# A change to a kernel

A Trainium2 kernel in Tile for eight cores. Each change is traced through the code before it is run; then its result is given, and at the end why.

## The inputs

From the reference program:

~~~python
D_MODEL = 1024
BATCH = 1
SEQ = 256
DEPTH = 2
N_META = 16
CHUNK = 128
PAD = CHUNK
ROPE_THETA = 10000.0
EPS = 1e-6
LB_FLOOR = 1e-30
RET_HEADS = 4
RET_DK = 128
RET_DV = 256
HG_HEADS = 8
HG_DK = 128
HG_DV = 128
DA_HEADS = 8
DA_DH = 64
DA_DV = 2 * DA_DH
N_BRANCH = 3
BRANCH_WIDTH = 1024
D_FF = 2816
CONV_W = 3
Q_BLOCK = 128
MASK_VALUE = -1e30
RET_QK_W = RET_HEADS * RET_DK
RET_V_W = RET_HEADS * RET_DV
HG_K_W = HG_HEADS * HG_DK
HG_V_W = HG_HEADS * HG_DV
DA_QK_W = DA_HEADS * 2 * DA_DH
DA_V_W = DA_HEADS * DA_DV
IN_SPLITS = (RET_QK_W, RET_QK_W, RET_V_W, RET_V_W, HG_K_W, HG_K_W, HG_V_W, HG_V_W, DA_QK_W, DA_QK_W, DA_V_W, N_BRANCH * D_MODEL)
IN_WIDTH = sum(IN_SPLITS)
F32 = jnp.float32
kernel_name = 'hybrid_retention_hgrn2_diffattn_block'
_drawn_inputs = setup_float32
def setup_float32(seed: int = 0) -> dict:
    key = jax.random.key(0)
    ks = jax.random.split(key, 16)
    def nrm(k, shape, scale):
        return jax.random.normal(k, shape, F32) * scale
    return {
        'x': nrm(ks[0], (BATCH, SEQ, D_MODEL), 1.0),
        'meta': nrm(ks[1], (N_META, D_MODEL), 1.0),
        'norm_mix_g': 1.0 + nrm(ks[2], (DEPTH, D_MODEL), 0.02),
        'w_in': nrm(ks[3], (DEPTH, D_MODEL, IN_WIDTH), D_MODEL ** -0.5),
        'w_branch': nrm(ks[4], (DEPTH, N_BRANCH, BRANCH_WIDTH, D_MODEL), BRANCH_WIDTH ** -0.5),
        'w_out': nrm(ks[5], (DEPTH, D_MODEL, D_MODEL), D_MODEL ** -0.5),
        'hg_lb': nrm(ks[6], (DEPTH, HG_K_W), 0.1),
        'da_lambda': nrm(ks[7], (DEPTH, 4, DA_DH), 0.1),
        'da_subln_g': 1.0 + nrm(ks[8], (DEPTH, DA_DV), 0.02),
        'norm_ffn_g': 1.0 + nrm(ks[9], (DEPTH, D_MODEL), 0.02),
        'w_ffn_in': nrm(ks[10], (DEPTH, D_MODEL, 2 * D_FF), D_MODEL ** -0.5),
        'ffn_conv_w': nrm(ks[11], (DEPTH, CONV_W, 2 * D_FF), CONV_W ** -0.5),
        'ffn_conv_b': nrm(ks[12], (DEPTH, 2 * D_FF), 0.01),
        'w_ffn_out': nrm(ks[13], (DEPTH, D_FF, D_MODEL), D_FF ** -0.5),
        'norm_final_g': 1.0 + nrm(ks[14], (D_MODEL,), 0.02),
    }
def setup_float32(seed=0):
    import zlib
    import numpy as np
    out = dict(_drawn_inputs(seed))
    spreads = {}
    factors = {'da_subln_g': 4.753,
     'norm_ffn_g': 2.723,
     'ffn_conv_b': 5.683,
     'norm_final_g': 8.311,
     'hg_lb': 8.0}
    for name, (base, spread) in spreads.items():
        noise = np.random.default_rng([zlib.crc32(name.encode()), seed]).standard_normal(out[name].shape)
        drawn = base * np.exp(spread * noise) if base else spread * noise
        out[name] = __import__('jax').numpy.asarray(drawn.astype(out[name].dtype))
    for name, factor in factors.items():
        out[name] = (out[name] * factor).astype(out[name].dtype)
    return out
def setup_inputs():
    return {k: jnp.asarray(v).astype(jnp.bfloat16) for k, v in setup_float32(0).items()}
~~~

## The kernel

This version passes the check below. Parts that the changes do not touch are left out, as marked.

~~~python
import contextlib
import math
import numpy as np
import concourse.bass as bass
from concourse import mybir
T = 272
NM = 16
TILES = [(0, 128), (128, 128), (256, 16)]
LEV = [1, 2, 4, 8, 16, 32, 64, 128, 256]
AX = ("core_a", "core_b", "hbm")
BF = mybir.dt.bfloat16
F32 = mybir.dt.float32
AF = mybir.ActivationFunctionType
OP = mybir.AluOpType
AXL = mybir.AxisListType
def input_shard_spec():
    return {
        "w_branch": (None, None, None, AX),
        "w_out": (None, None, AX),
        "w_ffn_out": (None, None, AX),
        "hg_lb": (None, AX),
    }
def _constants():
# ... lines 24 to 51 left out
    mats = np.stack([ident, perm(128), perm(64), causal], 1).astype(bf)
# ... lines 53 to 60 left out
    hm = np.tile(m, (4, 1, 1)).astype(bf)
# ... lines 62 to 74 left out
    def __init__(self, rec, kind, shape, dt, name):
        self.rec, self.kind, self.shape, self.dt, self.name = rec, kind, shape, dt, name
        self.real = None
        self.log = []
        self.uses = 0
        self.slot = None
    def __getitem__(self, idx):
        return View(self, (("idx", idx),), _box(self.shape, idx))
class View:
    def __init__(self, buf, chain, box):
        self.buf, self.chain, self.box = buf, chain, box
    def __getitem__(self, idx):
        return View(self.buf, self.chain + (("idx", idx),), self.box)
    def _m(self, name, *a, **k):
        return View(self.buf, self.chain + ((name, a, k),), self.box)
    def rearrange(self, *a, **k):
        return self._m("rearrange", *a, **k)
    def unsqueeze(self, *a, **k):
        return self._m("unsqueeze", *a, **k)
    def broadcast_to(self, *a, **k):
        return self._m("broadcast_to", *a, **k)
    def real(self):
        x = self.buf.real
        for c in self.chain:
            x = x[c[1]] if c[0] == "idx" else getattr(x, c[0])(*c[1], **c[2])
        return x
# ... lines 101 to 113 left out
def _hit(a, b):
    return all(x[0] < y[1] and y[0] < x[1] for x, y in zip(a, b))
def _res(x):
    return x.real() if isinstance(x, View) else x
class Op:
    __slots__ = ("alts", "preds", "succs", "bufs", "prio", "fin", "n", "lat", "bias", "dma", "pre", "pace")
WR = ("out", "accum_out")
class Rec:
    def __init__(self, engines, cap, filler):
        self.eng, self.cap, self.filler = engines, cap, filler
        self.ops, self.group = [], None
        self.slots = {}
    def buf(self, kind, shape, dt, name):
        return Buf(self, kind, list(shape), dt, name)
    def op(self, alts, reads, writes, lat=60, bias=0):
        o = Op()
        o.dma, o.pre, o.pace = 0, 0, False
        o.alts, o.preds, o.succs, o.bufs, o.n, o.lat, o.bias = alts, set(), [], set(), len(self.ops), lat, bias
        for wr, vs in ((False, reads), (True, writes)):
            for v in vs:
                if not isinstance(v, View):
                    continue
                for p, box, pw in v.buf.log:
                    if (pw or wr) and p is not o and _hit(box, v.box):
                        o.preds.add(p)
        for wr, vs in ((False, reads), (True, writes)):
            for v in vs:
                if isinstance(v, View):
                    v.buf.log.append((o, v.box, wr))
                    o.bufs.add(v.buf)
        for b in o.bufs:
            b.uses += 1
        self.ops.append(o)
        return o
    def dma_op(self, eng, run, reads, writes, cost, bias, issue=420, pre=1100):
        o = self.op([(eng, issue, run)], reads, writes, lat=pre + cost + 300, bias=bias)
        o.dma, o.pre, o.pace = cost, pre, eng == "SY" and cost > 500
        return o
    def _split(self, a, kw):
        r, w = [], []
        for i, x in enumerate(a):
            (w if i == 0 else r).append(x)
        for k, x in kw.items():
            (w if k in WR else r).append(x)
        return r, w
# ... lines 159 to 182 left out
    def begin(self):
        self.group = []
    def end(self):
        g, self.group = self.group, None
        r, w, c = [], [], 0
        for spec, meth, a, kw, cost in g:
            r1, w1 = self._split(a, kw)
            r += r1
            w += w1
            c += cost
        def run():
            for spec, meth, a, kw, cost in g:
                i = self._issue(spec, meth, a, kw)
            return i
        self.op([(g[0][0], c, run)], r, w)
    def plan(self, quiet=()):
        ops, cap = self.ops, self.cap
# ... lines 200 to 211 left out
        dma, end = 0.0, 0.0
# ... lines 213 to 293 left out
    def emit(self, plan, alloc, pace):
        pools = {k: [alloc(k, i) for i in range(n)] for k, n in self.cap.items()}
        last = {}
        for o, e, fn, nf, slots, after in plan:
            for b, i in slots:
                t = pools[b.kind][i]
                b.real = t[b.dt] if isinstance(t, dict) else t
            if nf:
                self.filler(nf)
            inst = fn()
            last[o] = inst
            if after is not None and last.get(after) is not None:
                pace(inst, last[after])
def kernel(tc, ins, outs):
    nc = tc.nc
    cos_sin_h, mats_h, hm_h, dec_h = _constants()
    cs_d = nc.inline_tensor(cos_sin_h, name="cs_c")
    mats_d = nc.inline_tensor(mats_h, name="mats_c")
    hm_d = nc.inline_tensor(hm_h, name="hm_c")
    dec_d = nc.inline_tensor(dec_h, name="dec_c")
    groups = [list(range(8))]
    with contextlib.ExitStack() as es:
        cp = es.enter_context(tc.sbuf_pool(name="const", bufs=1))
        pp = es.enter_context(tc.psum_pool(name="ps", bufs=1))
        pid = nc.sync.partition_id()
        nc.scalar.preload_act_table_set("natural_log_exp_and_others")
        NPS, NTF, NTB = 7, 12, 15
        fil = pp.tile([128, 512], F32, name="fil")
        fil_src = cp.tile([128, 512], BF, name="fil_src")
        nc.vector.memset(fil_src[:], 0.0)
        def filler(n):
            for _ in range(n):
                nc.tensor.matmul(fil[:, 0:T], lhsT=fil_src[:, 0:128], rhs=fil_src[:, 0:T], start=True, stop=True)
        R = Rec({"PE": nc.tensor, "V": nc.vector, "S": nc.scalar, "G": nc.gpsimd, "SY": nc.sync},
                {"ps": NPS, "tf": NTF, "tb": NTB}, filler)
        def alloc(kind, i):
            if kind == "ps":
                t = pp.tile([128, 512], F32, name=f"ps{i}")
                return {F32: t, BF: t[:].bitcast(BF)}
            return cp.tile([128, T], F32 if kind == "tf" else BF, name=f"{kind}{i}")
        def D(shape, dt, name):
            b = R.buf(None, shape, dt, name)
            b.real = cp.tile(list(shape), dt, name=name)
            return b
        def tf():
            return R.buf("tf", (128, T), F32, "tf")
        def tb():
            return R.buf("tb", (128, T), BF, "tb")
        def ps(dt=F32):
            return R.buf("ps", (128, 512 if dt == F32 else 1024), dt, "ps")
        def tt(out, a, b, op, n=T, fast=False, eng="V"):
            c = (70 + (0.52 if fast else 1.04) * n, 90 + 2.1 * n)
            R(eng, "tensor_tensor", out=out, in0=a, in1=b, op=op, cost=tuple(c[0] if x == "V" else c[1] for x in eng.split("|")))
        def ts(out, a, s1, op0, s2=None, op1=None, n=T, eng="V"):
            kw = dict(out=out, in0=a, scalar1=s1, scalar2=s2, op0=op0)
            if op1 is not None:
                kw["op1"] = op1
            R(eng, "tensor_scalar", cost=tuple(70 + 0.52 * n if x == "V" else 120 + 2.7 * n for x in eng.split("|")), **kw)
        def stt(out, a, s, b, op0, op1, n=T):
            R("V", "scalar_tensor_tensor", out=out, in0=a, scalar=s, in1=b, op0=op0, op1=op1, cost=80 + 1.04 * n)
        def act(out, a, f, n=T, **kw):
            R("S", "activation", out, a, f, cost=100 + 0.83 * n + 90 * len(kw), **kw)
        def copy(out, a, n=T, eng="V|S"):
            R(eng, "copy", out=out, in_=a, cost=tuple(70 + 1.04 * n if x == "V" else 100 + 0.83 * n for x in eng.split("|")))
        def mm(out, lhsT, rhs, start, stop, n=T, **kw):
            R("PE", "matmul", out, lhsT=lhsT, rhs=rhs, start=start, stop=stop, skip_group_check=True,
              cost=max(26, 0.5 * n), **kw)
        def tr(out, a, idn, n=128):
            R("PE", "transpose", out, a, idn, cost=max(30, 0.5 * n))
        def memset(x, v, eng="V", n=T):
            R(eng, "memset", x, v, cost=60 + 0.5 * n)
        def dma(out, src, cost=1500, eng="SY", bias=0):
            def run():
                return R.eng[eng].dma_start(out=_res(out), in_=_res(src() if callable(src) else src))
            R.dma_op(eng, run, [src], [out], cost, bias)
        x0, x1, x2 = (D((128, 1024), BF, f"x{i}") for i in range(3))
        mats = D((128, 4, 128), BF, "mats")
        sm = D((96, 128), BF, "sm")
# ... lines 372 to 375 left out
        cvr = D((16, 384), BF, "cvr")
        Hx = D((128, 8, T), BF, "Hx")
        hown = D((128, T), BF, "hown")
        gfin = x2
        ident, causal = mats[:, 0, :], mats[:, 3, :]
        Go = [D((128, 8, T), BF, f"go{n}") for n in range(3)]
        Gy = D((128, 8, T), BF, "gy")
        Gh1 = D((128, 8, T), BF, "gh1")
        Ga = [D((128 if i < 2 else 96, 8, T), BF, f"ga{i}") for i in range(3)]
        Gh = D((128, 8, T), BF, "gh")
        Gf = D((128, 8, 2, 128), BF, "gf")
        shared = [g.real[:] for g in (*Go, Gy, Gh1, *Ga, Gh, Gf)]
        xin = ins["x"][0]
        dma(x0[0:16, :], ins["meta"][:, :], 100, "S")
        dma(x0[16:128, :], xin[0:112, :], 700)
        dma(x1[:, :], xin[112:240, :], 800, "S")
        dma(x2[0:16, :], xin[240:256, :], 100)
        dma(mats[:], mats_d[:, :, :], 400, "S")
        memset(sm[:], 0.0)
        dma(sm[0:16, :], ins["norm_mix_g"][:, :].rearrange("l (k p) -> (l k) p", p=128), 50)
        dma(sm[16:32, :], ins["norm_ffn_g"][:, :].rearrange("l (k p) -> (l k) p", p=128), 50, "S")
        dma(sm[32:34, :], ins["hg_lb"][:, :], 50, "S")
        dma(sm[34:36, :], ins["da_subln_g"][:, :], 50, "S")
        wbuf = {}
        for nm in ("hgf", "hgq", "daq", "dak", "req", "rek", "hgg", "reg", "mg0", "mg1", "mg2"):
            wbuf[nm] = D((128, 8, 128), BF, f"w_{nm}")
        wbuf["v"] = D((128, 8, 512), BF, "w_v")
        wbuf["f"] = D((128, 2, 8, 352), BF, "w_f")
        W = [dict(wbuf) for _ in range(2)]
        for l in range(2):
# ... lines 406 to 408 left out
        def load_win(l):
            wi = ins["w_in"][l]
            def piece(dst, off):
                dma(dst, lambda: wi[:, bass.ds(off(), 128)].rearrange("(k p) n -> p k n", p=128), 1456)
            base = {"hgf": 4096, "hgq": 3072, "daq": 7168, "dak": 8192, "hgg": 6144, "reg": 2048,
                    "mg0": 10240, "mg1": 11264, "mg2": 12288}
            for nm in ("hgf", "hgq", "daq", "dak"):
                piece(W[l][nm][:], lambda b=base[nm]: pid * 128 + b)
            wv = W[l]["v"]
            piece(wv[:, :, 0:128], lambda: pid * 128 + 5120)
            piece(wv[:, :, 128:256], lambda: pid * 128 + 9216)
            piece(wv[:, :, 256:384], lambda: pid * 128 + 1024)
            piece(wv[:, :, 384:512], lambda: (pid // 2) * 256 + 1152 - (pid % 2) * 128)
            piece(W[l]["req"][:], lambda: (pid // 2) * 128)
            piece(W[l]["rek"][:], lambda: (pid // 2) * 128 + 512)
            for nm in ("hgg", "reg", "mg0", "mg1", "mg2"):
                piece(W[l][nm][:], lambda b=base[nm]: pid * 128 + b)
        def load_rest(l):
            for n in (1, 2, 0):
                dma(W[l]["b"][:, n], ins["w_branch"][l, n].rearrange("(p k) n -> p k n", k=8), 800)
            dma(W[l]["o"][:], ins["w_out"][l].rearrange("(p k) n -> p k n", k=8), 800)
            src = ins["w_ffn_out"][l].rearrange("(r c) n -> c r n", c=352)
            for i, n in ((0, 128), (1, 128), (2, 96)):
                dma(W[l]["2"][0:n, i], src[128 * i:128 * i + n], 1456 * n // 128)
        def load_wf(l):
            for h in range(2):
                dma(W[l]["f"][:, h], lambda h=h: ins["w_ffn_in"][l, :, bass.ds(pid * 352 + 2816 * h, 352)].rearrange(
                    "(k p) n -> p k n", p=128), 2200)
        load_win(0)
        dma(cs[:], cs_d[:, :, :], 900, "S")
        dma(hm[:], hm_d[:, :, :], 200, "S")
        dma(lamt[:], ins["da_lambda"][:, :, :].partition_broadcast(128), 400, "S")
        dma(dec[:], lambda: dec_d[bass.ds(pid // 2, 1)].rearrange("a p q -> (a p) q"), 400)
        memset(cvr[:], 0.0)
        for l in range(2):
            for h in range(2):
                dma(cvr[(l * 2 + h) * 3:(l * 2 + h) * 3 + 3, 0:352],
                    lambda l=l, h=h: ins["ffn_conv_w"][l, :, bass.ds(pid * 352 + 2816 * h, 352)], 50)
                dma(cvr[12 + l * 2 + h:13 + l * 2 + h, 0:352],
                    lambda l=l, h=h: ins["ffn_conv_b"][l:l + 1, bass.ds(pid * 352 + 2816 * h, 352)], 50)
        load_rest(0)
        load_wf(0)
        ones_bf = D((128, 128), BF, "ones_bf")
        memset(ones_bf[:], 1.0)
        ones_f = D((128, T), F32, "ones_f")
        memset(ones_f[:], 1.0)
        epsb = D((128, 1), F32, "epsb")
        memset(epsb[:], 1e-6)
        vt = [D((128, 512), BF, f"vt{j}") for j in range(3)]
        ret_at = D((128, 432), BF, "ret_at")
        wt = D((128, 432), BF, "wt")
        hD = D((128, 3, 128), BF, "hD")
# ... lines 461 to 474 left out
                    tr(p[:, 128 * k:128 * k + n], xt[0:n, 128 * kk:128 * kk + 128], mats[0:n, 0, 0:n])
                R.end()
                copy(Hx[:, 4 * hf:4 * hf + 4, o:o + n], p[:, 0:512].rearrange("p (k t) -> p k t", k=4)[:, :, 0:n], 4 * n)
        dma(hown[:], lambda: Hx.real[:, bass.ds(pid, 1), :].rearrange("p a t -> p (a t)"), 100)
        R.ops[-1].preds.update(p for p, b, w in Hx.log if w)
        smT = D((128, 96), F32, "smT")
        p = ps(BF)
        tr(p[:, 0:96], sm[:, :], mats[0:96, 0, 0:96])
# ... lines 483 to 505 left out
        R("V", "tensor_reduce", out=ls[:], in_=lp[:].rearrange("p a b c -> p (a b) c"), axis=AXL.X, op=OP.add, cost=340)
# ... lines 507 to 511 left out
        cvT = D((128, 3, 16), F32, "cvT")
# ... lines 513 to 519 left out
        def build_diag(l):
            for h in range(2):
                for i in range(3):
                    for j in range(3):
                        c = (l * 2 + h) * 3 + j
                        ts(dg[l][:, h * 3 + i, j, :], ident, cvT[:, i, c:c + 1], OP.mult, n=128, eng="V|G")
        coll = es.enter_context(tc.collective(replica_groups=groups, shared_outs=shared, sems=18))
        sem_it = iter(coll.sems)
        def bcast(dst, src, pat="R p f -> S p R f", cost=1547, **sizes):
            def run():
                sem = next(sem_it)
                inc = coll.remote_dma_broadcast_einops(_res(dst), _res(src), remote_sem=sem, repeat=pat,
                                                       sizes=sizes or None)
                coll.wait_inc(sem, inc, acquire=[_res(dst)])
            R.dma_op("G", run, [src], [dst], cost, 0, issue=60, pre=300)
        PERM = "R (a b) f -> S (R a) b f"
        def norm_in(H, gcol, want_col):
            Hg, sq = D_Hg, D_sq
            pss = ps()
            for k in range(8):
                ts(Hg[:, k], H[:, k], smT[:, gcol + k:gcol + k + 1], OP.mult)
            for c in range(4):
                R("S", "square", out=sq[:, 2 * c:2 * c + 2], in_=H[:, 2 * c:2 * c + 2], cost=550)
            for c in range(4):
                R.begin()
                for k in (2 * c, 2 * c + 1):
                    mm(pss[:, :T], ones_bf[:], sq[:, k], k == 0, k == 7)
                R.end()
            lnr = tf()
            act(lnr[:], pss[:, :T], AF.Ln, scale=1.0 / 1024, bias=epsb[:])
            r = D_r
            act(r[:], lnr[:], AF.Exp, scale=-0.5)
            rc = None
            if want_col:
                pc = ps()
                R.begin()
                for j, (o, n) in enumerate(TILES):
                    mm(pc[0:n, j:j + 1], r[0:1, o:o + n], ones_f[0:1, 0:1], True, True, 128)
                R.end()
                rc = D_rc
                copy(rc[:, 0:2], pc[:, 0:2], 2)
                copy(rc[0:16, 2:3], pc[0:16, 2:3], 1)
            return Hg, r, rc
        def proj(w, H):
            p = ps()
            for hf in range(2):
                R.begin()
                for k in range(4 * hf, 4 * hf + 4):
                    mm(p[:, :T], w[:, k, :], H[:, k, :], k == 0, k == 7)
                R.end()
            return p
        def nlsig(x):
            e, L = tf(), tf()
            act(e[:], x, AF.Exp, scale=-1.0)
            act(L[:], e[:], AF.Ln, bias=1.0)
            return L
        D_Hg, D_sq = D((128, 8, T), BF, "Hg"), D((128, 8, T), BF, "sq")
        D_r, D_rc = D((128, T), F32, "rstd"), D((128, 3), F32, "rcol")
        kf, hq = D((128, T), BF, "kf"), D((128, T), BF, "hq")
        csr = D((128, 4, T), BF, "csr")
        kd = D((128, T), BF, "kd")
        F = D((128, 9, T), BF, "F")
        pm_, pc_ = D((128, 2, 6, 32), F32, "pm_"), D((128, 2, 32), F32, "pc_")
        pm2 = D((16, 5, 16), F32, "pm2")
        o_hg, o_da, o_re = (D((128, T), BF, f"o{i}") for i in range(3))
        P = [D((128, 2, 256), BF, f"P{j}") for j in range(2)]
        dgm = [D((128, 2, 128), BF, f"dgm{j}") for j in range(2)]
        sml = [[D((128, 2), F32, f"sml{j}{i}") for i in range(3)] for j in range(2)]
        s2, P2, dg2 = D((48, T), F32, "s2"), D((48, T), BF, "P2"), D((48, 16), BF, "dg2")
        nm2, sl2, ri2 = (D((48, 1), F32, f"s2{i}") for i in range(3))
        qr, kr = D((128, T), BF, "qr"), D((128, T), BF, "kr")
        sgb = [D((128, T), BF, f"mg{n}_s") for n in range(3)]
        yb, h1b, h1, h2b, h2 = D((128, T), BF, "yb"), D((128, T), BF, "h1b"), D((128, T), F32, "h1"), D((128, T), BF, "h2b"), D((128, T), F32, "h2")
        ab = [D((128, T), BF, f"a{i}") for i in range(3)]
        wcol = [0, 272, 416]
        for l in range(2):
            w = W[l]
            H = Hx if l == 0 else Gh
            Hg, r, rc = norm_in(H, 8 * l, True)
            p = proj(w["hgf"], Hg)
            fl = tf()
            tt(fl[:], p[:, :T], r[:], OP.mult)
            ts(fl[:], fl[:], -43.0, OP.max)
            L = nlsig(fl[:])
# ... lines 604 to 607 left out
            R("V", "tensor_tensor_scan", out=cb[:], data0=ones_f[:], data1=lf[:], initial=0.0, op0=OP.mult, op1=OP.add, cost=620)
# ... lines 609 to 612 left out
            def roped(wname, pm, ti, outs_):
                p = proj(w[wname], Hg)
                qb = tb()
                copy(qb[:], p[:, :T])
                p2 = ps()
                mm(p2[:, :T], mats[:, pm, :], qb[:], True, True)
                t1, t2 = tb(), tb()
                tt(t1[:], qb[:], csr[:, ti], OP.mult, fast=True, eng="V|G")
                tt(t2[:], p2[:, :T], csr[:, ti + 1], OP.mult)
                for dst, lo, hi, a, b in outs_:
                    tt(dst, t1[lo:hi, a:b], t2[lo:hi, a:b], OP.add, n=b - a, fast=True)
# ... lines 624 to 626 left out
            for j, (o, n) in enumerate(TILES):
                p = ps()
                for hf in range(4):
                    R.begin()
                    for k in range(2 * hf, 2 * hf + 2):
                        mm(p[0:n, :], Hg[:, k, o:o + n], w["v"][:, k, :], k == 0, k == 7, 512)
                    R.end()
                act(vt[j][0:n, :], p[0:n, :], AF.Copy, 512, scale=rc[0:n, j:j + 1])
            for li, m in enumerate(LEV):
                Dm, E = tf(), tb()
                if m <= 64:
                    nb = T // (2 * m)
                    full = nb * 2 * m
                    def sp(x):
                        return x.rearrange("p (b h m) -> p b h m", h=2, m=m)
# ... lines 642 to 659 left out
                def pick(a, b):
                    return (kf[:, a:b], hq[:, a:b]) if v == 0 else (F[:, v - 1, a:b], F[:, v - 1, a:b])
# ... lines 662 to 674 left out
            R("V", "tensor_reduce", out=pc_[:], in_=pm_[:].rearrange("p j v q -> p j q v"), axis=AXL.X, op=OP.add, cost=470)
# ... lines 676 to 678 left out
            R("V", "tensor_reduce", out=hD[0:16, 2, 0:16], in_=pm2[:].rearrange("p v q -> p q v"), axis=AXL.X, op=OP.add, cost=150)
# ... lines 680 to 706 left out
            def sumsq(srcs):
                pss = ps()
                for i, s_ in enumerate(srcs):
                    q_ = tb()
                    act(q_[:], s_, AF.Square)
                    mm(pss[:, :T], ones_bf[:], q_[:], i == 0, i == len(srcs) - 1)
                ln = tf()
                act(ln[:], pss[:, :T], AF.Ln, scale=1.0 / (128 * len(srcs)), bias=epsb[:])
                return ln
            def gate(wname):
                p = proj(w[wname], Hg)
                g_, gc = tb(), tb()
                tt(g_[:], p[:, :T], r[:], OP.mult)
                ts(gc[:], g_[:], -43.0, OP.max)
                return g_, nlsig(gc[:])
            def gated(src, ln, gl, dst):
                g_, L = gl
                s_ = tb()
                L2 = tf()
                stt(L2[:], ln[:], 0.5, L[:], OP.mult, OP.add)
                act(s_[:], L2[:], AF.Exp, scale=-1.0)
                s3 = tb()
                tt(s3[:], s_[:], g_[:], OP.mult, fast=True)
                tt(dst, src, s3[:], OP.mult)
            ghg = gate("hgg")
            lnh = sumsq([oh[:, :T]])
            gated(oh[:, :T], lnh, ghg, o_hg[:])
            bcast(Go[1][:], o_hg[:], PERM, b=8)
            pw = ps()
            for j, (o, n) in enumerate(TILES):
                kn = o + n
# ... lines 738 to 746 left out
                    R("V", "tensor_reduce", out=nmx[:], in_=sv, axis=AXL.X, op=OP.max, negate=True, cost=80 + 2.08 * kn)
# ... lines 748 to 764 left out
                    R("V", "tensor_reduce", out=nm2[:], in_=s2[:], axis=AXL.X, op=OP.max, negate=True, cost=350)
# ... lines 766 to 778 left out
            def av(vcol, A):
                po_ = ps()
                R.begin()
                for j, (o, n) in enumerate(TILES):
                    mm(po_[:, o:T], vt[j][:, vcol:vcol + 128], A[:, wcol[j]:wcol[j] + T - o], j == 0, j == 2, T - o)
                R.end()
                return po_
            od = av(128, wt)
            lnd = sumsq([od[:, :T]])
            sd = tf()
            act(sd[:], lnd[:], AF.Exp, scale=-0.5)
            stt(o_da[:], od[:, :T], sub[:, l:l + 1], sd[:], OP.mult, OP.mult)
            bcast(Go[2][:], o_da[:], PERM, b=8)
            roped("req", 1, 0, [(qr[:], 0, 128, 0, T)])
            roped("rek", 1, 0, [(kr[:], 0, 128, 0, T)])
            psr = ps()
            R.begin()
            for j, (o, n) in enumerate(TILES):
                mm(psr[0:n, wcol[j]:wcol[j] + T - o], kr[:, o:o + n], qr[:, o:T], True, True, T - o)
            R.end()
            tt(ret_at[:, 0:416], psr[:, 0:416], dec[:, 0:416], OP.mult, 416)
            tt(ret_at[0:16, 416:432], psr[0:16, 416:432], dec[0:16, 416:432], OP.mult, 16)
            or0 = av(256, ret_at)
            or1 = av(384, ret_at)
            lnr_ = sumsq([or0[:, :T], or1[:, :T]])
            grg = gate("reg")
            gated(or0[:, :T], lnr_, grg, o_re[:])
            bcast(Go[0][:], o_re[:], PERM, b=8)
            for n in range(3):
                _, L = gate(f"mg{n}")
                act(sgb[n][:], L[:], AF.Exp, scale=-1.0)
# ... lines 810 to 826 left out
            bcast(Gy[:], yb[:], PERM, b=8)
            p = proj(w["o"], Gy)
            hprev = hown if l == 0 else h2
            tt(h1b[:], p[:, :T], hprev[:], OP.add)
            bcast(Gh1[:], h1b[:])
            tt(h1[:], p[:, :T], hprev[:], OP.add)
            if l == 0:
                build_diag(0)
                build_diag(1)
            Hf, rf, _ = norm_in(Gh1, 16 + 8 * l, False)
            for i, n in ((0, 128), (1, 128), (2, 96)):
                cps = []
                for h in range(2):
# ... lines 840 to 851 left out
                    R.end()
                    cps.append(pc)
                gx, gc, e, e2, s_, s3 = (tf() for _ in range(6))
                ts(gx[0:n], cps[0][0:n, :T], cvT[0:n, i, 12 + 2 * l:13 + 2 * l], OP.add, n=2 * T)
                ts(gc[0:n], gx[0:n], -43.0, OP.max)
                act(e[0:n], gc[0:n], AF.Exp, scale=-1.0)
                act(e2[0:n], e[0:n], AF.Ln, bias=1.0)
                act(s_[0:n], e2[0:n], AF.Exp, scale=-1.0)
                tt(s3[0:n], s_[0:n], gx[0:n], OP.mult)
                stt(ab[i][0:n], cps[1][0:n, :T], cvT[0:n, i, 13 + 2 * l:14 + 2 * l], s3[0:n], OP.add, OP.mult)
                bcast(Ga[i][:], ab[i][0:n, :], cost=1547 * n // 128)
            if l == 0:
                load_wf(1)
# ... lines 865 to 867 left out
                for k in range(8):
                    mm(p[:, :T], w["2"][0:n, i, k, :], Ga[i][:, k, :], i == 0 and k == 0, i == 2 and k == 7)
                R.end()
            tt(h2b[:], p[:, :T], h1[:], OP.add)
            if l == 0:
                bcast(Gh[:], h2b[:])
                tt(h2[:], p[:, :T], h1[:], OP.add)
                dma(gfin[:], ins["norm_final_g"][:].partition_broadcast(128), 800)
            else:
                pt = ps(BF)
                R.begin()
                for j in range(2):
                    tr(pt[:, 128 * j:128 * j + 128], h2b[:, 16 + 128 * j:144 + 128 * j], ident)
                R.end()
                hft = D((128, 2, 128), BF, "hft")
                copy(hft[:].rearrange("p a b -> p (a b)"), pt[:, 0:256], 256)
                bcast(Gf[:], hft[:], "R p a b -> S p R a b")
                for j in range(2):
                    ss = D((128, 3), F32, f"ss{j}")
                    act(D_sq[:, :, 0:128], Gf[:, :, j, :], AF.Square, 1024, accum_out=ss[:, 0:1])
                    act(ss[:, 1:2], ss[:, 0:1], AF.Ln, 1, scale=1.0 / 1024, bias=epsb[:])
                    act(ss[:, 2:3], ss[:, 1:2], AF.Exp, 1, scale=-0.5)
                    ot = (x0, x1)[j]
                    stt(ot[:].rearrange("p (r d) -> p r d", r=8), Gf[:, :, j, :], ss[:, 2:3],
                        gfin[:].rearrange("p (r d) -> p r d", r=8), OP.mult, OP.mult, 1024)
                    dma(outs[0][0, 128 * j:128 * j + 128, :], ot[:], 800)
        def pace(inst, after):
            tc.add_manual_dep(inst.ins, after.ins.name,
                              mybir.DependencyInfo(mybir.DependencyClass.Sync, mybir.DependencyReason.DATA), reason="pace")
        plan, end, sends = R.plan()
        for _ in range(2):
            p2 = R.plan(sends)
            sends = p2[2]
            if p2[1] < end:
                plan, end = p2[0], p2[1]
        with nc.allow_low_precision("scores feed a bf16 matmul"), tc.manual_schedule():
            R.emit(plan, alloc, pace)
~~~

## The check

Each version is built for the chip and then run in the instruction-level simulator with its race detector on. The run must end, and the outputs must be finite and agree with the reference within bounds. A version can fail by a data race, a semaphore race, a deadlock, NaN or inf, wrong values, a read of memory that it has not written, or a refusal by the build. The simulator fills memory that was never written with NaN and refuses most reads of bytes that still belong to an earlier tile. Tile gives a tile its slot at its first write; tiles of one tag take their slots in the order in which the code first writes them, while other ready work may be reordered; a deadlock over slots is found when the kernel is built.

## Change 1, to the kernel above

~~~diff
--- before.py
+++ after.py
@@ -4,6 +4,7 @@
 import concourse.bass as bass
 from concourse import mybir
 T = 272
+BIAS = {"hg": 0, "da": 1500, "re": 3000, "rqk": 0}
 NM = 16
 TILES = [(0, 128), (128, 128), (256, 16)]
 LEV = [1, 2, 4, 8, 16, 32, 64, 128, 256]
@@ -145,9 +146,9 @@
             b.uses += 1
         self.ops.append(o)
         return o
-    def dma_op(self, eng, run, reads, writes, cost, bias, issue=420, pre=1100):
+    def dma_op(self, eng, run, reads, writes, cost, bias, issue=420, pre=1100, paced=False):
         o = self.op([(eng, issue, run)], reads, writes, lat=pre + cost + 300, bias=bias)
-        o.dma, o.pre, o.pace = cost, pre, eng == "SY" and cost > 500
+        o.dma, o.pre, o.pace = cost, pre, paced
         return o
     def _split(self, a, kw):
         r, w = [], []
@@ -311,15 +312,19 @@
     mats_d = nc.inline_tensor(mats_h, name="mats_c")
     hm_d = nc.inline_tensor(hm_h, name="hm_c")
     dec_d = nc.inline_tensor(dec_h, name="dec_c")
+    sel_h = np.zeros((4, 8, 128))
+    for h in range(4):
+        sel_h[h, 2 * h:2 * h + 2] = 1.0
+    sel_d = nc.inline_tensor(sel_h.astype(dec_h.dtype), name="sel_c")
     groups = [list(range(8))]
     with contextlib.ExitStack() as es:
         cp = es.enter_context(tc.sbuf_pool(name="const", bufs=1))
         pp = es.enter_context(tc.psum_pool(name="ps", bufs=1))
         pid = nc.sync.partition_id()
         nc.scalar.preload_act_table_set("natural_log_exp_and_others")
-        NPS, NTF, NTB = 7, 12, 15
+        NPS, NTF, NTB = 7, 12, 13
         fil = pp.tile([128, 512], F32, name="fil")
-        fil_src = cp.tile([128, 512], BF, name="fil_src")
+        fil_src = cp.tile([128, T], BF, name="fil_src")
         nc.vector.memset(fil_src[:], 0.0)
         def filler(n):
             for _ in range(n):
@@ -362,10 +367,10 @@
             R("PE", "transpose", out, a, idn, cost=max(30, 0.5 * n))
         def memset(x, v, eng="V", n=T):
             R(eng, "memset", x, v, cost=60 + 0.5 * n)
-        def dma(out, src, cost=1500, eng="SY", bias=0):
+        def dma(out, src, cost=1500, eng="SY", bias=0, paced=False, after=None):
             def run():
                 return R.eng[eng].dma_start(out=_res(out), in_=_res(src() if callable(src) else src))
-            R.dma_op(eng, run, [src], [out], cost, bias)
+            R.dma_op(eng, run, [src, after], [out], cost, bias, paced=paced)
         x0, x1, x2 = (D((128, 1024), BF, f"x{i}") for i in range(3))
         mats = D((128, 4, 128), BF, "mats")
         sm = D((96, 128), BF, "sm")
@@ -383,23 +388,27 @@
         Gh1 = D((128, 8, T), BF, "gh1")
         Ga = [D((128 if i < 2 else 96, 8, T), BF, f"ga{i}") for i in range(3)]
         Gh = D((128, 8, T), BF, "gh")
-        Gf = D((128, 8, 2, 128), BF, "gf")
-        shared = [g.real[:] for g in (*Go, Gy, Gh1, *Ga, Gh, Gf)]
+        Gf = D((128, 8, 2, 130), BF, "gf")
+        Gr = D((128, 8, T), BF, "gr")
+        Gs, Gq1, Gq2 = (D((8, T), BF, f"gs{i}") for i in range(3))
+        shared = [g.real[:] for g in (*Go, Gy, Gh1, *Ga, Gh, Gf, Gr, Gs, Gq1, Gq2)]
         xin = ins["x"][0]
-        dma(x0[0:16, :], ins["meta"][:, :], 100, "S")
-        dma(x0[16:128, :], xin[0:112, :], 700)
-        dma(x1[:, :], xin[112:240, :], 800, "S")
-        dma(x2[0:16, :], xin[240:256, :], 100)
-        dma(mats[:], mats_d[:, :, :], 400, "S")
+        dma(x0[0:16, :], ins["meta"][:, :], 100, "S", 40000)
+        dma(x0[16:128, :], xin[0:112, :], 700, "SY", 40000)
+        dma(x1[:, :], xin[112:240, :], 800, "S", 35000)
+        dma(x2[0:16, :], xin[240:256, :], 100, "SY", 35000)
+        dma(mats[:], mats_d[:, :, :], 400, "S", 40000)
         memset(sm[:], 0.0)
         dma(sm[0:16, :], ins["norm_mix_g"][:, :].rearrange("l (k p) -> (l k) p", p=128), 50)
         dma(sm[16:32, :], ins["norm_ffn_g"][:, :].rearrange("l (k p) -> (l k) p", p=128), 50, "S")
         dma(sm[32:34, :], ins["hg_lb"][:, :], 50, "S")
         dma(sm[34:36, :], ins["da_subln_g"][:, :], 50, "S")
+        dma(sm[36:38, :], lambda: ins["norm_ffn_g"][:, bass.ds(pid * 128, 128)], 50)
+        dma(sm[38:40, :], lambda: ins["norm_mix_g"][:, bass.ds(pid * 128, 128)], 50)
         wbuf = {}
-        for nm in ("hgf", "hgq", "daq", "dak", "req", "rek", "hgg", "reg", "mg0", "mg1", "mg2"):
+        for nm in ("hgf", "hgq", "daq", "dak", "rqk", "hgg", "reg", "mg0", "mg1", "mg2"):
             wbuf[nm] = D((128, 8, 128), BF, f"w_{nm}")
-        wbuf["v"] = D((128, 8, 512), BF, "w_v")
+        wbuf["v"] = D((128, 8, 384), BF, "w_v")
         wbuf["f"] = D((128, 2, 8, 352), BF, "w_f")
         W = [dict(wbuf) for _ in range(2)]
         for l in range(2):
@@ -409,7 +418,7 @@
         def load_win(l):
             wi = ins["w_in"][l]
             def piece(dst, off):
-                dma(dst, lambda: wi[:, bass.ds(off(), 128)].rearrange("(k p) n -> p k n", p=128), 1456)
+                dma(dst, lambda: wi[:, bass.ds(off(), 128)].rearrange("(k p) n -> p k n", p=128), 1456, paced=l == 1)
             base = {"hgf": 4096, "hgq": 3072, "daq": 7168, "dak": 8192, "hgg": 6144, "reg": 2048,
                     "mg0": 10240, "mg1": 11264, "mg2": 12288}
             for nm in ("hgf", "hgq", "daq", "dak"):
@@ -418,34 +427,32 @@
             piece(wv[:, :, 0:128], lambda: pid * 128 + 5120)
             piece(wv[:, :, 128:256], lambda: pid * 128 + 9216)
             piece(wv[:, :, 256:384], lambda: pid * 128 + 1024)
-            piece(wv[:, :, 384:512], lambda: (pid // 2) * 256 + 1152 - (pid % 2) * 128)
-            piece(W[l]["req"][:], lambda: (pid // 2) * 128)
-            piece(W[l]["rek"][:], lambda: (pid // 2) * 128 + 512)
+            piece(W[l]["rqk"][:], lambda: (pid % 2) * 512 + (pid // 2) * 128)
             for nm in ("hgg", "reg", "mg0", "mg1", "mg2"):
                 piece(W[l][nm][:], lambda b=base[nm]: pid * 128 + b)
         def load_rest(l):
             for n in (1, 2, 0):
-                dma(W[l]["b"][:, n], ins["w_branch"][l, n].rearrange("(p k) n -> p k n", k=8), 800)
-            dma(W[l]["o"][:], ins["w_out"][l].rearrange("(p k) n -> p k n", k=8), 800)
+                dma(W[l]["b"][:, n], ins["w_branch"][l, n].rearrange("(p k) n -> p k n", k=8), 800, paced=l == 1)
+            dma(W[l]["o"][:], ins["w_out"][l].rearrange("(p k) n -> p k n", k=8), 800, paced=l == 1)
             src = ins["w_ffn_out"][l].rearrange("(r c) n -> c r n", c=352)
             for i, n in ((0, 128), (1, 128), (2, 96)):
-                dma(W[l]["2"][0:n, i], src[128 * i:128 * i + n], 1456 * n // 128)
+                dma(W[l]["2"][0:n, i], src[128 * i:128 * i + n], 1456 * n // 128, paced=l == 1)
         def load_wf(l):
             for h in range(2):
                 dma(W[l]["f"][:, h], lambda h=h: ins["w_ffn_in"][l, :, bass.ds(pid * 352 + 2816 * h, 352)].rearrange(
-                    "(k p) n -> p k n", p=128), 2200)
+                    "(k p) n -> p k n", p=128), 2200, paced=l == 1)
         load_win(0)
         dma(cs[:], cs_d[:, :, :], 900, "S")
         dma(hm[:], hm_d[:, :, :], 200, "S")
         dma(lamt[:], ins["da_lambda"][:, :, :].partition_broadcast(128), 400, "S")
         dma(dec[:], lambda: dec_d[bass.ds(pid // 2, 1)].rearrange("a p q -> (a p) q"), 400)
+        sel = D((8, 128), BF, "sel")
+        dma(sel[:], lambda: sel_d[bass.ds(pid // 2, 1)].rearrange("a p q -> (a p) q"), 10)
         memset(cvr[:], 0.0)
-        for l in range(2):
-            for h in range(2):
-                dma(cvr[(l * 2 + h) * 3:(l * 2 + h) * 3 + 3, 0:352],
-                    lambda l=l, h=h: ins["ffn_conv_w"][l, :, bass.ds(pid * 352 + 2816 * h, 352)], 50)
-                dma(cvr[12 + l * 2 + h:13 + l * 2 + h, 0:352],
-                    lambda l=l, h=h: ins["ffn_conv_b"][l:l + 1, bass.ds(pid * 352 + 2816 * h, 352)], 50)
+        for h in range(2):
+            dma(cvr[h * 6:h * 6 + 6, 0:352],
+                lambda h=h: ins["ffn_conv_w"][:, :, bass.ds(pid * 352 + 2816 * h, 352)].rearrange("l j n -> (l j) n"), 50)
+            dma(cvr[12 + h * 2:14 + h * 2, 0:352], lambda h=h: ins["ffn_conv_b"][:, bass.ds(pid * 352 + 2816 * h, 352)], 50)
         load_rest(0)
         load_wf(0)
         ones_bf = D((128, 128), BF, "ones_bf")
@@ -454,7 +461,7 @@
         memset(ones_f[:], 1.0)
         epsb = D((128, 1), F32, "epsb")
         memset(epsb[:], 1e-6)
-        vt = [D((128, 512), BF, f"vt{j}") for j in range(3)]
+        vt = [D((128, 384), BF, f"vt{j}") for j in range(3)]
         ret_at = D((128, 432), BF, "ret_at")
         wt = D((128, 432), BF, "wt")
         hD = D((128, 3, 128), BF, "hD")
@@ -475,8 +482,7 @@
                     tr(p[:, 128 * k:128 * k + n], xt[0:n, 128 * kk:128 * kk + 128], mats[0:n, 0, 0:n])
                 R.end()
                 copy(Hx[:, 4 * hf:4 * hf + 4, o:o + n], p[:, 0:512].rearrange("p (k t) -> p k t", k=4)[:, :, 0:n], 4 * n)
-        dma(hown[:], lambda: Hx.real[:, bass.ds(pid, 1), :].rearrange("p a t -> p (a t)"), 100)
-        R.ops[-1].preds.update(p for p, b, w in Hx.log if w)
+        dma(hown[:], lambda: Hx.real[:, bass.ds(pid, 1), :].rearrange("p a t -> p (a t)"), 100, after=Hx[:])
         smT = D((128, 96), F32, "smT")
         p = ps(BF)
         tr(p[:, 0:96], sm[:, :], mats[0:96, 0, 0:96])
@@ -521,19 +527,19 @@
             for h in range(2):
                 for i in range(3):
                     for j in range(3):
-                        c = (l * 2 + h) * 3 + j
+                        c = h * 6 + l * 3 + j
                         ts(dg[l][:, h * 3 + i, j, :], ident, cvT[:, i, c:c + 1], OP.mult, n=128, eng="V|G")
-        coll = es.enter_context(tc.collective(replica_groups=groups, shared_outs=shared, sems=18))
+        coll = es.enter_context(tc.collective(replica_groups=groups, shared_outs=shared, sems=26))
         sem_it = iter(coll.sems)
-        def bcast(dst, src, pat="R p f -> S p R f", cost=1547, **sizes):
+        def bcast(dst, src, pat="R p f -> S p R f", cost=1547, bias=0, **sizes):
             def run():
                 sem = next(sem_it)
                 inc = coll.remote_dma_broadcast_einops(_res(dst), _res(src), remote_sem=sem, repeat=pat,
                                                        sizes=sizes or None)
                 coll.wait_inc(sem, inc, acquire=[_res(dst)])
-            R.dma_op("G", run, [src], [dst], cost, 0, issue=60, pre=300)
+            R.dma_op("G", run, [src], [dst], cost, bias, issue=60, pre=300)
         PERM = "R (a b) f -> S (R a) b f"
-        def norm_in(H, gcol, want_col):
+        def norm_in(H, gcol):
             Hg, sq = D_Hg, D_sq
             pss = ps()
             for k in range(8):
@@ -549,17 +555,29 @@
             act(lnr[:], pss[:, :T], AF.Ln, scale=1.0 / 1024, bias=epsb[:])
             r = D_r
             act(r[:], lnr[:], AF.Exp, scale=-0.5)
-            rc = None
-            if want_col:
-                pc = ps()
-                R.begin()
-                for j, (o, n) in enumerate(TILES):
-                    mm(pc[0:n, j:j + 1], r[0:1, o:o + n], ones_f[0:1, 0:1], True, True, 128)
-                R.end()
-                rc = D_rc
-                copy(rc[:, 0:2], pc[:, 0:2], 2)
-                copy(rc[0:16, 2:3], pc[0:16, 2:3], 1)
-            return Hg, r, rc
+            return Hg, r
+        def send_row(src, dst):
+            q_, pss = tb(), ps()
+            act(q_[:], src, AF.Square)
+            mm(pss[0:1, :T], ones_bf[:, 0:1], q_[:], True, True)
+            row = rows[row_it[0] % 2]
+            row_it[0] += 1
+            copy(row[:], pss[0:1, :T])
+            bcast(dst[:], row[:], "R p f -> S (R p) f", 60)
+        def gather_ln(G_, lhs, width):
+            pr, ln = ps(), tf()
+            mm(pr[:, :T], lhs, G_[:], True, True)
+            act(ln[:], pr[:, :T], AF.Ln, scale=1.0 / width, bias=epsb[:])
+            return ln
+        def rcol(r):
+            pc = ps()
+            R.begin()
+            for j, (o, n) in enumerate(TILES):
+                mm(pc[0:n, j:j + 1], r[0:1, o:o + n], ones_f[0:1, 0:1], True, True, 128)
+            R.end()
+            copy(D_rc[:, 0:2], pc[:, 0:2], 2)
+            copy(D_rc[0:16, 2:3], pc[0:16, 2:3], 1)
+            return D_rc
         def proj(w, H):
             p = ps()
             for hf in range(2):
@@ -573,12 +591,13 @@
             act(e[:], x, AF.Exp, scale=-1.0)
             act(L[:], e[:], AF.Ln, bias=1.0)
             return L
-        D_Hg, D_sq = D((128, 8, T), BF, "Hg"), D((128, 8, T), BF, "sq")
-        D_r, D_rc = D((128, T), F32, "rstd"), D((128, 3), F32, "rcol")
+        D_Hg = D((128, 8, T), BF, "Hg")
+        D_r, D_r2, D_rc = D((128, T), F32, "rstd"), D((128, T), F32, "rstd2"), D((128, 3), F32, "rcol")
         kf, hq = D((128, T), BF, "kf"), D((128, T), BF, "hq")
         csr = D((128, 4, T), BF, "csr")
         kd = D((128, T), BF, "kd")
         F = D((128, 9, T), BF, "F")
+        D_sq = F
         pm_, pc_ = D((128, 2, 6, 32), F32, "pm_"), D((128, 2, 32), F32, "pc_")
         pm2 = D((16, 5, 16), F32, "pm2")
         o_hg, o_da, o_re = (D((128, T), BF, f"o{i}") for i in range(3))
@@ -587,15 +606,23 @@
         sml = [[D((128, 2), F32, f"sml{j}{i}") for i in range(3)] for j in range(2)]
         s2, P2, dg2 = D((48, T), F32, "s2"), D((48, T), BF, "P2"), D((48, 16), BF, "dg2")
         nm2, sl2, ri2 = (D((48, 1), F32, f"s2{i}") for i in range(3))
-        qr, kr = D((128, T), BF, "qr"), D((128, T), BF, "kr")
+        qkx, qkr = D((128, T), BF, "qkx"), D((128, 2, T), BF, "qkr")
+        rows = [D((1, T), BF, f"row{i}") for i in range(2)]
+        row_it = [0]
         sgb = [D((128, T), BF, f"mg{n}_s") for n in range(3)]
         yb, h1b, h1, h2b, h2 = D((128, T), BF, "yb"), D((128, T), BF, "h1b"), D((128, T), F32, "h1"), D((128, T), BF, "h2b"), D((128, T), F32, "h2")
         ab = [D((128, T), BF, f"a{i}") for i in range(3)]
+        hg_ = D((128, T), F32, "hg_")
+        hft = D((128, 2, 130), BF, "hft")
         wcol = [0, 272, 416]
         for l in range(2):
             w = W[l]
-            H = Hx if l == 0 else Gh
-            Hg, r, rc = norm_in(H, 8 * l, True)
+            if l == 0:
+                Hg, r = norm_in(Hx, 0)
+            else:
+                Hg, r = Gh, D_r
+                act(r[:], gather_ln(Gq2, ones_bf[0:8, :], 1024)[:], AF.Exp, scale=-0.5)
+            rc = rcol(r)
             p = proj(w["hgf"], Hg)
             fl = tf()
             tt(fl[:], p[:, :T], r[:], OP.mult)
@@ -629,9 +656,9 @@
                 for hf in range(4):
                     R.begin()
                     for k in range(2 * hf, 2 * hf + 2):
-                        mm(p[0:n, :], Hg[:, k, o:o + n], w["v"][:, k, :], k == 0, k == 7, 512)
+                        mm(p[0:n, 0:384], Hg[:, k, o:o + n], w["v"][:, k, :], k == 0, k == 7, 384)
                     R.end()
-                act(vt[j][0:n, :], p[0:n, :], AF.Copy, 512, scale=rc[0:n, j:j + 1])
+                act(vt[j][0:n, :], p[0:n, 0:384], AF.Copy, 384, scale=rc[0:n, j:j + 1])
             for li, m in enumerate(LEV):
                 Dm, E = tf(), tb()
                 if m <= 64:
@@ -731,7 +758,7 @@
             ghg = gate("hgg")
             lnh = sumsq([oh[:, :T]])
             gated(oh[:, :T], lnh, ghg, o_hg[:])
-            bcast(Go[1][:], o_hg[:], PERM, b=8)
+            bcast(Go[1][:], o_hg[:], PERM, bias=BIAS["hg"], b=8)
             pw = ps()
             for j, (o, n) in enumerate(TILES):
                 kn = o + n
@@ -788,22 +815,23 @@
             sd = tf()
             act(sd[:], lnd[:], AF.Exp, scale=-0.5)
             stt(o_da[:], od[:, :T], sub[:, l:l + 1], sd[:], OP.mult, OP.mult)
-            bcast(Go[2][:], o_da[:], PERM, b=8)
-            roped("req", 1, 0, [(qr[:], 0, 128, 0, T)])
-            roped("rek", 1, 0, [(kr[:], 0, 128, 0, T)])
+            bcast(Go[2][:], o_da[:], PERM, bias=BIAS["da"], b=8)
+            roped("rqk", 1, 0, [(qkx[:], 0, 128, 0, T)])
+            bcast(Gr[:], qkx[:], bias=BIAS["rqk"])
+            dma(qkr[:], lambda: Gr.real[:, bass.ds((pid // 2) * 2, 2), :], 200, after=Gr[:])
             psr = ps()
             R.begin()
             for j, (o, n) in enumerate(TILES):
-                mm(psr[0:n, wcol[j]:wcol[j] + T - o], kr[:, o:o + n], qr[:, o:T], True, True, T - o)
+                mm(psr[0:n, wcol[j]:wcol[j] + T - o], qkr[:, 1, o:o + n], qkr[:, 0, o:T], True, True, T - o)
             R.end()
             tt(ret_at[:, 0:416], psr[:, 0:416], dec[:, 0:416], OP.mult, 416)
             tt(ret_at[0:16, 416:432], psr[0:16, 416:432], dec[0:16, 416:432], OP.mult, 16)
             or0 = av(256, ret_at)
-            or1 = av(384, ret_at)
-            lnr_ = sumsq([or0[:, :T], or1[:, :T]])
+            send_row(or0[:, :T], Gs)
+            lnr_ = gather_ln(Gs, sel[:], 256)
             grg = gate("reg")
             gated(or0[:, :T], lnr_, grg, o_re[:])
-            bcast(Go[0][:], o_re[:], PERM, b=8)
+            bcast(Go[0][:], o_re[:], PERM, bias=BIAS["re"], b=8)
             for n in range(3):
                 _, L = gate(f"mg{n}")
                 act(sgb[n][:], L[:], AF.Exp, scale=-1.0)
@@ -827,13 +855,16 @@
             bcast(Gy[:], yb[:], PERM, b=8)
             p = proj(w["o"], Gy)
             hprev = hown if l == 0 else h2
-            tt(h1b[:], p[:, :T], hprev[:], OP.add)
+            ts(hg_[:], hprev[:], smT[:, 36 + l:37 + l], OP.mult)
+            stt(h1b[:], p[:, :T], smT[:, 36 + l:37 + l], hg_[:], OP.mult, OP.add)
             bcast(Gh1[:], h1b[:])
             tt(h1[:], p[:, :T], hprev[:], OP.add)
+            send_row(h1[:], Gq1)
             if l == 0:
                 build_diag(0)
                 build_diag(1)
-            Hf, rf, _ = norm_in(Gh1, 16 + 8 * l, False)
+            Hf, rf = Gh1, D_r2
+            act(rf[:], gather_ln(Gq1, ones_bf[0:8, :], 1024)[:], AF.Exp, scale=-0.5)
             for i, n in ((0, 128), (1, 128), (2, 96)):
                 cps = []
                 for h in range(2):
@@ -852,13 +883,13 @@
                     R.end()
                     cps.append(pc)
                 gx, gc, e, e2, s_, s3 = (tf() for _ in range(6))
-                ts(gx[0:n], cps[0][0:n, :T], cvT[0:n, i, 12 + 2 * l:13 + 2 * l], OP.add, n=2 * T)
+                ts(gx[0:n], cps[0][0:n, :T], cvT[0:n, i, 12 + l:13 + l], OP.add, n=2 * T)
                 ts(gc[0:n], gx[0:n], -43.0, OP.max)
                 act(e[0:n], gc[0:n], AF.Exp, scale=-1.0)
                 act(e2[0:n], e[0:n], AF.Ln, bias=1.0)
                 act(s_[0:n], e2[0:n], AF.Exp, scale=-1.0)
                 tt(s3[0:n], s_[0:n], gx[0:n], OP.mult)
-                stt(ab[i][0:n], cps[1][0:n, :T], cvT[0:n, i, 13 + 2 * l:14 + 2 * l], s3[0:n], OP.add, OP.mult)
+                stt(ab[i][0:n], cps[1][0:n, :T], cvT[0:n, i, 14 + l:15 + l], s3[0:n], OP.add, OP.mult)
                 bcast(Ga[i][:], ab[i][0:n, :], cost=1547 * n // 128)
             if l == 0:
                 load_wf(1)
@@ -868,29 +899,40 @@
                 for k in range(8):
                     mm(p[:, :T], w["2"][0:n, i, k, :], Ga[i][:, k, :], i == 0 and k == 0, i == 2 and k == 7)
                 R.end()
-            tt(h2b[:], p[:, :T], h1[:], OP.add)
             if l == 0:
+                ts(hg_[:], h1[:], smT[:, 39:40], OP.mult)
+                stt(h2b[:], p[:, :T], smT[:, 39:40], hg_[:], OP.mult, OP.add)
                 bcast(Gh[:], h2b[:])
                 tt(h2[:], p[:, :T], h1[:], OP.add)
-                dma(gfin[:], ins["norm_final_g"][:].partition_broadcast(128), 800)
+                send_row(h2[:], Gq2)
+                dma(gfin[:, 0:128], lambda: ins["norm_final_g"][bass.ds(pid * 128, 128)].partition_broadcast(128), 100)
             else:
+                memset(hft[:, :, 128:130], 0.0, "G", 4)
+                tt(h2b[:], p[:, :T], h1[:], OP.add)
                 pt = ps(BF)
                 R.begin()
                 for j in range(2):
                     tr(pt[:, 128 * j:128 * j + 128], h2b[:, 16 + 128 * j:144 + 128 * j], ident)
                 R.end()
-                hft = D((128, 2, 128), BF, "hft")
-                copy(hft[:].rearrange("p a b -> p (a b)"), pt[:, 0:256], 256)
+                ss = D((128, 2, 3), F32, "ss")
+                ptv = pt[:, 0:256].rearrange("p (j d) -> p j d", j=2)
+                tt(hft[:, :, 0:128], ptv, gfin[:, 0:128].unsqueeze(1).broadcast_to([128, 2, 128]), OP.mult, 256)
+                for j in range(2):
+                    act(D_sq[:, j, 0:128], pt[:, 128 * j:128 * j + 128], AF.Square, 128, accum_out=ss[:, j, 0:1])
+                copy(hft[:, :, 128:129], ss[:, :, 0:1], 2, "V")
                 bcast(Gf[:], hft[:], "R p a b -> S p R a b")
+                R("V", "tensor_reduce", out=ss[:, :, 0:1], in_=Gf[:, :, :, 128:129].rearrange("p r j c -> p j c r"), axis=AXL.X,
+                  op=OP.add, cost=90)
+                act(ss[:, :, 1:2], ss[:, :, 0:1], AF.Ln, 2, scale=1.0 / 1024, bias=epsb[:])
+                act(ss[:, :, 2:3], ss[:, :, 1:2], AF.Exp, 2, scale=-0.5)
                 for j in range(2):
-                    ss = D((128, 3), F32, f"ss{j}")
-                    act(D_sq[:, :, 0:128], Gf[:, :, j, :], AF.Square, 1024, accum_out=ss[:, 0:1])
-                    act(ss[:, 1:2], ss[:, 0:1], AF.Ln, 1, scale=1.0 / 1024, bias=epsb[:])
-                    act(ss[:, 2:3], ss[:, 1:2], AF.Exp, 1, scale=-0.5)
                     ot = (x0, x1)[j]
-                    stt(ot[:].rearrange("p (r d) -> p r d", r=8), Gf[:, :, j, :], ss[:, 2:3],
-                        gfin[:].rearrange("p (r d) -> p r d", r=8), OP.mult, OP.mult, 1024)
-                    dma(outs[0][0, 128 * j:128 * j + 128, :], ot[:], 800)
+                    ov = ot[:].rearrange("p (r d) -> p r d", r=8)
+                    if j == 0:
+                        ts(ov, Gf[:, :, j, 0:128], ss[:, j, 2:3], OP.mult, n=1024)
+                    else:
+                        act(ov, Gf[:, :, j, 0:128], AF.Copy, 1024, scale=ss[:, j, 2:3])
+                    dma(outs[0][0, 128 * j:128 * j + 128, :], ot[:], 800, ("SY", "S")[j])
         def pace(inst, after):
             tc.add_manual_dep(inst.ins, after.ins.name,
                               mybir.DependencyInfo(mybir.DependencyClass.Sync, mybir.DependencyReason.DATA), reason="pace")
@@ -900,5 +942,6 @@
             sends = p2[2]
             if p2[1] < end:
                 plan, end = p2[0], p2[1]
+        print("MODEL", end)
         with nc.allow_low_precision("scores feed a bf16 matmul"), tc.manual_schedule():
             R.emit(plan, alloc, pace)
~~~

### Trace

1. The diff, in order.
- `BIAS` is added. `dma_op` takes `paced`, and `o.pace` no longer depends on SY and cost.
- `sel_h`/`sel_d` (4,8,128) are new. `NTB` goes 15→13 and `fil_src` shrinks to T columns.
- `dma` gains `paced` and `after`, with reads `[src, after]`.
- `Gf` widens to 130. `Gr` (128,8,T) and `Gs, Gq1, Gq2` (8,T) are new and shared.
- `sm` rows 36:40 are loaded. `req`/`rek` become `rqk`, and `w_v` and `vt` go 512→384 columns.
- `cvr` rows are reordered. `hown` uses `after=Hx[:]`. Semaphores go 18→26.
- `norm_in` is cut, with `send_row`, `gather_ln` and `rcol` new. `D_sq = F`.
- `D_r2`, `qkx`, `qkr`, `rows` and `hg_` are new, and `hft` moves up.
- Retention, both residual sends, the FFN norm, the conv bias columns and the final norm are rewritten.

2. Semaphores. Each layer calls `bcast` for Go[1], Go[2], Gr, Gs, Go[0], Gy, Gh1, Gq1 and three Ga, which is 11. Layer 0 adds Gh and Gq2 (13); layer 1 adds Gf (12). The total is 25 against `sems=26`, so `next(sem_it)` never runs dry. The old count is 8+1 per layer, 18, matching its constant. One semaphore stays unused: nothing increments it and nothing waits on it. No semaphore serves two broadcasts.

3. SBUF bytes per partition.
- Freed: tb 2·544=1088, fil_src 480, w_v 2048, one of req/rek 2048, sq 4352, vt 768. Sum 10784.
- Added: Gr 4352, three rows-gathers 1632, sel 256, rows 1088, hg_ 1088, D_r2 1088, qkx+qkr over qr+kr 544, Gf 64, hft 8. Sum 10120.
- The total shrinks. PSUM stays `fil` plus seven banks, eight in all.

4. `fil_src` is read at 0:128 and 0:T, both inside T=272.

5. Is the dynamic SBUF read ordered? `dma(qkr[:], lambda: Gr.real[...], 200, after=Gr[:])`: the lambda is not a View, but `after` is, so `op` finds the Gr broadcast in its log as a predecessor. Emission follows the broadcast, whose `coll.wait_inc(sem, inc, acquire=[_res(dst)])` names Gr. `hown` likewise gets the writers of Hx, as the removed `preds.update` line gave. For ordinary DMAs `after` is None and the isinstance test skips it.

6. Retention operands. Even pid loads offset (pid//2)·128, the old `req`; odd pid loads 512 more, the old `rek`. Both were roped with `1, 0`. `"R p f -> S p R f"` puts rank R at `Gr[:, R]`. For pid 0 the slice is 0:2, for pid 5 it is 4:6, for pid 7 it is 6:8, inside 8. `qkr[:, 0]` is q and `qkr[:, 1]` is k; the matmul takes k stationary and q moving, as before.

7. Retention norm. V columns 256:384 come from 1024+pid·128, so the ranks 2h and 2h+1 hold the halves of head h. `sel_h[h, 2h:2h+2] = 1` sums those two rows, with width 256: the old two-part `sumsq`. The `dec_h` dtype lies in `_constants`, left out; a mismatch with the BF `sel` is not shown. `vt` and `av(256, ...)` stay within 384.

8. `send_row`. The matmul writes `pss[0:1, :T]` and the copy reads that same row. `"R p f -> S (R p) f"` with p=1 fills partition R of an 8-row tile, so `G_[:]` is fully written before `mm(pr[:, :T], lhs, G_[:])`, with K=8 on both operands. `row` alternates 0,1,0,1,0; each reuse finds the earlier send as a reader in the log, and `o_hg` is reused between layers in the same form.

9. Can a fast core overwrite a gather buffer still being read?
- Gr: its layer-0 read feeds psr, or0 and the Gs send; every core needs all Gs rows before layer 1.
- Gs: its read feeds o_re and the Go[0] send.
- Gq1 and Gh1: their reads feed all three `ab` and the Ga sends.
- Gq2, Gh and Gf are filled once.
- Thus each layer-1 write stands behind data that its reader sent after reading. The chain goes through completion waits, including the DMA into qkr.

10. Could the added waits on G lock up? All cores emit one common plan, so sends and waits come in one order. Each send's inputs precede it in that plan. The fewer `tb` slots go through `plan`, left out; `send_row` holds one and `roped` three at most, far below 13.

11. Gains. `sm` 36:38 holds norm_ffn_g and 38:40 norm_mix_g at pid·128, after the whole-tile memset. The transpose covers 96 rows; the line filling `smT` from it is left out, though smT has 96 columns. `smT[:, 36+l]` scales h1 for its own layer; `smT[:, 39]` is the layer-1 mix gain for Gh. `h1b = p·g + h·g`, while the sum of squares uses ungained `h1`, matching an RMS norm. `h1` and `h2` remain ungained residuals.

12. `D_sq = F`: layer 0 writes F[:, 0:8] before the HGRN levels write it, and layer 1 writes F[:, 0:2, 0:128] at the end. Both are in the same log, so WAR and WAW edges exist.

13. Conv rows: `cvr[h*6 + l*3 + j]` and `12 + 2h + l`. `build_diag` uses `h*6 + l*3 + j`; the biases are read at `12 + l` and `14 + l`. Layer 1, h=1, j=2 gives 11, and its bias gives 15. All match the loads.

14. Final norm. `gfin[:, 0:128]` holds the local gain, and pt is token by local feature. Columns 0:128 of hft come from the tt, 128 from the copy of ss, 129 from the memset, so the broadcast reads nothing unwritten. The reduce turns [128,2,1,8] into [128,2,1], written in float32 after the copy read the same ss. Each tt or stt has one PSUM tensor.

15. ACT and VectorE both read `pt`, one bank. Does that collide? The Trainium skill's PSUM page says read against read on one bank and quadrant raises the error. Tile's bank tracker serializes same-bank pairs of two engines within one tensor, and both reads go through one tile, which closes it.

16. Precision: the row sums pass through bf16 once, about 0.4% at worst, halved by the square root. That is at the level of the other bf16 steps.

17. Weighing: no fault follows from the printed lines. The riskiest new access is the SBUF copy out of Gr, closed by `after=Gr[:]` together with `acquire=[_res(dst)]`. What remains rests on left-out lines: the smT copy, the dec dtype, and the planner with 13 tb slots. The forecast is a pass.

Verdict before the run: it passes the check (chance of passing: 75 in 100).

### Result

The version passed the check.

## Why change 1 passed

A near version read memory that it had not written, or went out of bounds:

~~~text
concourse.bass_interp.WorkerFailure: Worker process crashed during simulation: 1 (exit code 1), 2 (exit code 1), 3 (exit code 1), 4 (exit code 1), 5 (exit code 1), 6 (exit code 1), 7 (exit code 1), 8 (exit code 1)
Worker 1 raised RuntimeError: Attempt to read data for sbuf tensor hft_232 (id: 130) accessed memory that's partially uninitialized
(The other workers' errors are in this exception's `raised`, and on stderr.)
~~~

From that version to this one:

~~~diff
--- before.py
+++ after.py
@@ -614,4 +614,5 @@
         ab = [D((128, T), BF, f"a{i}") for i in range(3)]
         hg_ = D((128, T), F32, "hg_")
+        hft = D((128, 2, 130), BF, "hft")
         wcol = [0, 272, 416]
         for l in range(2):
@@ -907,4 +908,5 @@
                 dma(gfin[:, 0:128], lambda: ins["norm_final_g"][bass.ds(pid * 128, 128)].partition_broadcast(128), 100)
             else:
+                memset(hft[:, :, 128:130], 0.0, "G", 4)
                 tt(h2b[:], p[:, :T], h1[:], OP.add)
                 pt = ps(BF)
@@ -913,5 +915,5 @@
                     tr(pt[:, 128 * j:128 * j + 128], h2b[:, 16 + 128 * j:144 + 128 * j], ident)
                 R.end()
-                hft, ss = D((128, 2, 130), BF, "hft"), D((128, 2, 3), F32, "ss")
+                ss = D((128, 2, 3), F32, "ss")
                 ptv = pt[:, 0:256].rearrange("p (j d) -> p j d", j=2)
                 tt(hft[:, :, 0:128], ptv, gfin[:, 0:128].unsqueeze(1).broadcast_to([128, 2, 128]), OP.mult, 256)
~~~

The easiest place to break was the padded send of `hft`. The change widens the tile to `(128, 2, 130)`, but its data writers cover only columns 0:128 (the `tt` with `gfin`) and 128:129 (`copy(hft[:, :, 128:129], ss[:, :, 0:1], 2, "V")`). `bcast(Gf[:], hft[:], ...)` still reads all 130. Column 129 is written only by `memset(hft[:, :, 128:130], 0.0, "G", 4)`, traced before the copy and the send. `Rec.op` links overlapping accesses, so the send follows the memset, and the copy overwrites the zero in column 128 afterwards.

The near version declared `hft` beside `ss` inside the else branch and had no memset. Its message names `hft_232` as "partially uninitialized". That matches the missing column, and the broadcast is the only reader of `hft` in the printed code, though the message does not name the instruction. The deciding rule is the checker's: most reads of bytes never written are refused, the send's here included, even though the printed lines never use column 129 of `Gf` (the reduce takes 128:129, the scaling 0:128). What the near version would do on a chip was not run.

The declaration moved up to before the layer loop; the memset is what supplies the bytes.

The trace in hindsight. The forecast was right. Step 14 decided it: it split `hft` into 0:128, 128 and 129, and gave each its writer, "129 from the memset". Step 17 instead named the copy out of `Gr` as the riskiest access; the near version's run shows that a missing write to `hft` stops the kernel.

One step is false. Step 10 asks about "the added waits on G": by default `wait_inc` only declares a count and holds no engine; later accesses to the `acquire` buffers wait.

The recount of 25 broadcasts against 26 semaphores, and of 10784 bytes freed against 10120 added, agrees. The pass settles the doubts over the `sel` dtype, the `smT` copy and 13 `tb` slots, all of which rested on left-out lines, for this checked run only.

To carry over. When a tile is widened with padding and then sent whole by a `repeat=` broadcast, as here, list which write covers each column range, padding included, before the send; a column the receiver never uses must still be written for this checker.
